# A change to a kernel

A Trainium2 kernel in raw Bass. Each change is traced through the code before it is run; then its result is given, and at the end why.

## The inputs

From the reference program:

~~~python
D_MODEL = 1024
BATCH = 1
SEQ = 512
DEPTH = 1
GLA_HEADS = 4
GLA_DK = 128
GLA_DV = 256
GLA_GATE_RANK = 16
GLA_GATE_NORM = 16.0
GLA_CHUNK = 64
SWA_HEADS = 16
SWA_KV_HEADS = 4
SWA_HEAD_DIM = 64
SWA_WINDOW = 128
SWA_BLOCK = 128
ROPE_THETA = 500000.0
ROPE_DIM = SWA_HEAD_DIM // 4
PEER_HEADS = 8
PEER_NKEYS = 128
PEER_EXPERTS = PEER_NKEYS * PEER_NKEYS
PEER_QDIM = 256
PEER_TOPK = 16
PEER_TOKEN_BLOCK = 128
NORM_EPS = 1e-6
GLA_KW = GLA_HEADS * GLA_DK
GLA_VW = GLA_HEADS * GLA_DV
SWA_QW = SWA_HEADS * SWA_HEAD_DIM
SWA_KVW = SWA_KV_HEADS * SWA_HEAD_DIM
IN_SPLITS = (GLA_KW, GLA_KW, GLA_VW, GLA_VW, GLA_GATE_RANK, SWA_QW, SWA_KVW, SWA_KVW, D_MODEL, D_MODEL)
IN_WIDTH = sum(IN_SPLITS)
IN_SPLIT_POINTS = tuple(int(v) for v in np.cumsum(IN_SPLITS)[:-1])
DEPTH_2 = 2
N_MIXERS = 2
GDN_K_HEADS = 8
GDN_V_HEADS = 16
GDN_HEAD_K = 128
GDN_HEAD_V = 128
GDN_CONV = 4
GDN_CHUNK = 64
GDN_QK = GDN_K_HEADS * GDN_HEAD_K
GDN_V = GDN_V_HEADS * GDN_HEAD_V
SC_CONV = 3
def setup_inputs(seed=0):
    out = dict(first_inputs(seed))
    for name, value in second_inputs(seed + 1).items():
        if name != "x":
            out[name + "_2"] = value
    return out
def setup_inputs(seed=0):
    import zlib
    import numpy as np
    out = dict(_drawn_inputs(seed))
    spreads = {}
    factors = {'gla_norm_g': 4.431,
     'q_norm_g': 8.0,
     'k_norm_g': 8.0,
     'attn_sinks': 8.0,
     'norm_ffn_g': 8.0}
    for name, (base, spread) in spreads.items():
        noise = np.random.default_rng([zlib.crc32(name.encode()), seed]).standard_normal(out[name].shape)
        drawn = base * np.exp(spread * noise) if base else spread * noise
        out[name] = __import__('jax').numpy.asarray(drawn.astype(out[name].dtype))
    for name, factor in factors.items():
        out[name] = (out[name] * factor).astype(out[name].dtype)
    return out
~~~

## The kernel

This version passes the check below. Parts that the changes do not touch are left out, as marked.

~~~python
from contextlib import ExitStack
import numpy as np
import concourse.bass as bass
from concourse import mybir
F32 = mybir.dt.float32
F32R = mybir.dt.float32r
U32 = mybir.dt.uint32
ALU = mybir.AluOpType
ACT = mybir.ActivationFunctionType
AX_X = mybir.AxisListType.X
P = 128
T = 512
NT = T // P
D = 1024
KD = D // P
EPS = 1e-6
C = 64
NCH = T // C
GLA_H, GLA_DK, GLA_DV, GLA_R = 4, 128, 256, 16
GLA_COLS = 2 * GLA_DK + 2 * GLA_DV
SWA_H, SWA_KV, HD = 16, 4, 64
# ... lines 22 to 26 left out
GDN_KH, GDN_VH = 8, 16
# ... lines 28 to 31 left out
TOP = 224 * 1024 - 128
NEG = -1e30
def mm3(pe, out, lhs, rhs, start, stop):
    (lh, ll), (rh, rl) = lhs, rhs
    pe.matmul(out, lh, rh, start=start, stop=False)
    pe.matmul(out, lh, rl, start=False, stop=False)
    return pe.matmul(out, ll, rh, start=False, stop=stop)
# ... lines 39 to 46 left out
def flat(ap):
    return ap.rearrange("p a b -> p (a b)")
class Phase:
# ... lines 50 to 58 left out
    def sb(self, name, shape, dt=F32):
        return self.ctx.enter_context(self.nc.sbuf_tensor(f"{self.tag}_{name}", shape, dt))
    def psum(self, name="ps"):
        return self.ctx.enter_context(self.nc.psum_tensor(f"{self.tag}_{name}", [P, 8, 512], F32))
    def sem(self, name):
        self.sems.append(self.nc.alloc_semaphore(f"{self.tag}_{name}"))
        return self.sems[-1]
class Ahead:
    def __init__(self, nc, tag, below, shape, src):
        size = int(np.prod(shape[1:])) * 4
        at = TOP - below * 1024
        self.raw = nc.alloc_sbuf_tensor_at(f"{tag}_first_raw", shape, F32, offset=at + 2 * size)
        self.wh = nc.alloc_sbuf_tensor_at(f"{tag}_first_wh", shape, F32R, offset=at)
        self.wl = nc.alloc_sbuf_tensor_at(f"{tag}_first_wl", shape, F32R, offset=at + size)
        self.src = src
        self.raw_in, self.w_hi, self.w_lo = (nc.alloc_semaphore(f"{tag}_first_{n}") for n in ("raw_in", "w_hi", "w_lo"))
class GlaFirst:
    def __init__(self, nc, w_dram, glr_dram):
        self.raw = nc.alloc_sbuf_tensor_at("gla_raw", [P, KD, GLA_COLS], F32, offset=TOP - 24 * 1024)
# ... lines 78 to 81 left out
        self.raw_in, self.glr_in, self.zeroed = (nc.alloc_semaphore(f"gla_first_{n}") for n in ("raw_in", "glr_in", "zeroed"))
class GateFirst:
    def __init__(self, nc, w_dram):
        shape = [P, KD, P]
        self.raw = [nc.alloc_sbuf_tensor_at(f"swa_raw{u}", shape, F32, offset=TOP - (12 - 4 * u) * 1024) for u in range(2)]
        self.wh = nc.alloc_sbuf_tensor_at("swa_wh0", shape, F32R, offset=TOP - 36 * 1024)
        self.wl = nc.alloc_sbuf_tensor_at("swa_wl0", shape, F32R, offset=TOP - 32 * 1024)
        self.src = [w_dram[f, 0][:, 0] for f in range(2)]
        self.w_in = [nc.alloc_semaphore(f"swa_first_w_in{u}") for u in range(2)]
        self.w_hi, self.w_lo, self.gate_mm = (nc.alloc_semaphore(f"swa_first_{n}") for n in ("w_hi", "w_lo", "gate_mm"))
class GdnFirst:
    def __init__(self, nc):
# ... lines 94 to 100 stand in the diff
        xn = [ph.sb(f"xn{i}", [P, D]) for i in range(2)]
        gain = ph.sb("gain", [P, D])
        ss, ms, rt, rs = (ph.sb(n, [P, NT]) for n in ("ss", "ms", "rt", "rs"))
        ps = ph.psum()
        x_in = [ph.sem(f"x_in{n}") for n in range(NT)]
        ident_in, gain_in, squared, mean_ok, root_ok, rstd_ok, scaled, turned, hi_ok, lo_ok = (
            ph.sem(n) for n in ("ident_in", "gain_in", "squared", "mean_ok", "root_ok", "rstd_ok", "scaled", "turned", "hi_ok", "lo_ok"))
        def rows(n):
            return slice(n * P, (n + 1) * P)
        def by_k(n):
            return ps[:, 2 * n:2 * n + 2, :].rearrange("p a (b c) -> p (a b) c", c=P)
        with nc.Block() as block:
            @block.sync
            def _(sp):
                for n in range(0, NT, 2):
                    sp.dma_start(x[:, n, :], x_dram[rows(n), :]).then_inc(x_in[n], 16)
                sp.dma_start(ident[:], ident_dram).then_inc(ident_in, 16)
                sp.dma_start(first.glr[:], first.glr_dram).then_inc(first.glr_in, 16)
                sp.dma_start(first.raw[:], first.w_dram).then_inc(first.raw_in, 16)
            @block.gpsimd
            def _(pool):
                pool.memset(first.gh[:].bitcast(F32), 0.0).then_inc(first.zeroed, 1)
                pool.memset(first.gl[:].bitcast(F32), 0.0).then_inc(first.zeroed, 1)
# ... lines 124 to 164 left out
def gla(nc, hh, hl, oa, ident, drams, first, nxt):
    w_dram, glr_dram, gk2_dram, bgk_dram, gain_dram, tri_dram, reset_dram = drams
    with Phase(nc, "gla") as ph:
        weights = [P, KD, GLA_COLS]
        wh = nc.alloc_sbuf_tensor_at("gla_wh", weights, F32R, offset=TOP - 72 * 1024)
        wl = nc.alloc_sbuf_tensor_at("gla_wl", weights, F32R, offset=TOP - 48 * 1024)
        raw, raw_in, gh, gl, glr, glr_in = first.raw, first.raw_in, first.gh, first.gl, first.glr, first.glr_in
# ... lines 172 to 179 left out
        reset = ph.sb("reset", [P, T])
# ... lines 181 to 194 left out
        S = ph.sb("S", [P, NCH, GLA_DV])
# ... lines 196 to 202 left out
        ps = ph.psum()
        small_in, gain_in = ph.sem("small_in"), ph.sem("gain_in")
        zeroed = ph.sem("zeroed")
# ... lines 206 to 208 left out
        w_hi, w_lo = ph.sem("w_hi"), ph.sem("w_lo")
# ... lines 210 to 251 left out
                def split(h):
                    act.wait_ge(raw_in, 16 * (h + 1))
                    act.activation(wh[:, :, QK], raw[:, :, QK], ACT.Copy).then_inc(w_hi, 1)
                    act.activation(wh[:, :, VR], raw[:, :, VR], ACT.Copy).then_inc(w_hi, 1)
# ... lines 256 to 302 left out
                def split(h, part):
                    cols = (QK, VR)[part]
                    dve.wait_ge(w_hi, 2 * h + part + 1)
                    dve.tensor_tensor(wl[:, :, cols], raw[:, :, cols], wh[:, :, cols].bitcast(F32), ALU.subtract).then_inc(w_lo, 1)
# ... lines 307 to 448 left out
def swa_heads(nc, ps, hh, hl, qT, kT, v, ident, drams, first, gates):
    w_dram, qg_dram, kg_dram, cos_dram, sin_dram = drams
    NH = GRP + 1
    with Phase(nc, "sh") as ph:
        raw = first.raw
        wh = [first.wh, ph.sb("wh1", [P, KD, SWA_COLS], F32R)]
        wl = [first.wl, ph.sb("wl1", [P, KD, SWA_COLS], F32R)]
        raw_in, w_hi, w_lo = first.raw_in, first.w_hi, first.w_lo
# ... lines 457 to 471 left out
        heads = range(SWA_KV)
# ... lines 473 to 491 left out
                def split(h):
                    act.wait_ge(raw_in, 16 * (h + 1))
                    if h >= 2:
                        act.wait_ge(proj, (h - 1) * NT)
                    act.activation(wh[h % 2][:], raw[:], ACT.Copy).then_inc(w_hi, 1)
# ... lines 497 to 585 left out
def swa_attend(nc, ps, hh, hl, qT, kT, v, ob, ga, ident, drams, first, nxt):
# ... lines 587 to 590 left out
    with Phase(nc, "swa") as ph:
# ... lines 592 to 596 left out
        raw = first.raw
        wh = [first.wh, ph.sb("wh1", [P, KD, P], F32R)]
        wl = [first.wl, ph.sb("wl1", [P, KD, P], F32R)]
        w_in, w_hi, w_lo, gate_mm = first.w_in, first.w_hi, first.w_lo, first.gate_mm
# ... lines 601 to 606 left out
        with nc.Block() as block:
# ... lines 608 to 724 left out
            def _(pe):
                def score(u):
# ... lines 727 to 730 left out
                    for s in range(GRP):
                        half = slice((s // 2) * HD, (s // 2 + 1) * HD)
# ... lines 733 to 745 left out
                ahead = gates()
# ... lines 747 to 771 left out
def merge(nc, hh, hl, oa, ob, mt, ga, w_dram, first, nxt):
    with Phase(nc, "mrg") as ph:
        raw = [first.raw, ph.sb("raw1", [P, 2, KD, P])]
        wh = [first.wh, ph.sb("wh1", [P, 2, KD, P], F32R)]
        wl = [first.wl, ph.sb("wl1", [P, 2, KD, P], F32R)]
# ... lines 777 to 779 left out
        ps = ph.psum()
        raw_in, w_hi, w_lo = [first.raw_in, ph.sem("raw_in")], [first.w_hi, ph.sem("w_hi")], [first.w_lo, ph.sem("w_lo")]
# ... lines 782 to 797 left out
                def split(j, u):
                    act.wait_ge(raw_in[u], 16 * (j + 1))
                    after(act, gemm[u], (u + 1) * j)
                    act.activation(wh[u][:], raw[u][:], ACT.Copy).then_inc(w_hi[u], 1)
# ... lines 802 to 818 left out
                def split(j, u):
                    dve.wait_ge(w_hi[u], j + 1)
                    dve.tensor_tensor(wl[u][:], raw[u][:], wh[u][:].bitcast(F32), ALU.subtract).then_inc(w_lo[u], 1)
# ... lines 822 to 851 left out
class Arena:
    def __init__(self, nc, ph, nbytes, name, start=None):
# ... lines 854 to 863 left out
    def sb(self, name, shape, dt=F32):
        at = self.here
        self.here += (int(np.prod(shape[1:])) * 4 + 31) // 32 * 32
        assert self.here <= self.end, name
        return self.nc.alloc_sbuf_tensor_at(f"{self.tag}_{name}", shape, dt, offset=at)
def project(nc, tag, src, kt, w_dram, res_dram, x, store, first, ident, hh, hl, post_dram=None, pre_dram=None, nxt=None, start=None):
    RAW, RING, LAST = 3, 5, TAIL
    post, pre = post_dram is not None, pre_dram is not None
    HALF = D // 2
    with Phase(nc, tag) as ph:
        area = Arena(nc, ph, 57 * 1024 + 512, "area", start)
        raw = [first.raw] + [area.sb(f"raw{i}", [P, D]) for i in range(1, RAW)]
        wh = [first.wh] + [area.sb(f"wh{i}", [P, D], F32R) for i in range(1, RING)]
        wl = [first.wl] + [area.sb(f"wl{i}", [P, D], F32R) for i in range(1, RING)]
# ... lines 878 to 880 left out
        ps = ph.psum()
        w_hi, w_lo = first.w_hi, first.w_lo
        raw_in = [first.raw_in] + [ph.sem(f"raw_in{i}") for i in range(1, RAW)]
# ... lines 884 to 1013 left out
def peer(nc, hh, hl, x, ident, drams, g_dram, h_dram, load, store, first_q):
# ... lines 1015 to 1018 left out
    UB, RING, Q, GT, PER = 2, 3, 4, 64, 16
# ... lines 1020 to 1035 left out
    with Phase(nc, "pe") as ph:
        u_raw = [flat(x[:])[:, i * 2048:(i + 1) * 2048].rearrange("p (k c) -> p k c", k=KD) for i in range(2)]
        split = Arena(nc, ph, 48 * 1024, "split")
# ... lines 1039 to 1052 left out
        area = Arena(nc, ph, 80 * 1024 + 640, "arena")
        iota = area.sb("iota", [P, NKEYS])
        area.keep()
        raw, wh, wl = first_q.raw, first_q.wh, first_q.wl
        raw_in, w_hi, w_lo = first_q.raw_in, first_q.w_hi, first_q.w_lo
# ... lines 1058 to 1081 left out
        first = [area.sb(f"first{u}", [P, Q, NKEYS]) for u in range(4)]
# ... lines 1083 to 1093 left out
        ps = ph.psum()
# ... lines 1095 to 1128 left out
        with nc.Block() as block:
# ... lines 1130 to 1201 left out
            def _(act):
# ... lines 1203 to 1277 left out
                def body(j):
                    for r in range(BODY):
                        t, it = j * BODY + (A_END + r), j * BODY + r
                        split_u(t + AHEAD, t + AHEAD, 16 * ((t + AHEAD) // 2 + 1))
                        for e in range(UB):
                            gelu(t, t, e, 16 * (t // 2))
                            for q in range(2 * e, 2 * e + 2):
# ... lines 1285 to 1287 left out
                                at = (r % 4) * PER + q * Q
# ... lines 1289 to 1545 left out
            def _(pe):
# ... lines 1547 to 1613 left out
                def weighed(i):
                    for r in range(2):
# ... lines 1616 to 1622 left out
                        for o in range(2 * ND):
# ... lines 1624 to 1626 left out
                            rows = slice(n * P, (n + 1) * P)
                            for e in range(UB):
                                last = mm3(pe, ps[:, (o + 4) % 8, :], (whi[r][:, e, rows], wlo[r][:, e, rows]),
# ... lines 1630 to 1635 left out
                for m in range(NT):
                    pe.wait_ge(normed, m + 1)
# ... lines 1638 to 1646 stand in the diff
        weights, at0 = [P, KD, 2 * P], (TOP - 24 * 1024, TOP - 48 * 1024)
# ... lines 1648 to 1653 stand in the diff
        one = ph.sb("one", [P, 1])
        cs = [ph.sb(f"cs{u}", [P, 2, T]) for u in range(2)]
        kqp = [ph.sb(f"kqp{u}", [P, NCH, 4, C]) for u in range(2)]
        sqq = ph.sb("sqq", [P, NCH, 2, C])
        E = [ph.sb(f"e{u}", [P, NCH, C]) for u in range(2)]
# ... lines 1659 to 1674 stand in the diff
        tmp = area[:, 2 * C * C:2 * C * C + 1024]
        DIAG = H * C + H
        def halves(first):
            both = area[:, first:first + 2 * DIAG].rearrange("p (b x) -> p b x", b=2)[:, :, 0:H * C]
            return both.rearrange("p b (r c) -> p b r c", c=C)
        ath, uth = halves(0), halves(C * C)
        LO, HI = slice(32, 48), slice(0, 16)
        grow, yrow, erow, egrow, ekrow, dlrow, reset = (area[LO, i * T:(i + 1) * T] for i in range(7))
# ... lines 1683 to 1688 left out
            return ps[:, bank + i // 4, (i % 4) * P:(i % 4 + 1) * P]
        def wide(tile, i, first):
# ... lines 1691 to 1701 stand in the diff
            return w_dram[n % KH, n // KH]
        def packed(h, field):
            return pk_dram[h][:, :, field].rearrange("i p f -> p i f")
        work = [(j + 1) * (H - 1 - j) + H for j in range(H - 1)]
        OWN = KH + 2
        room = [0] * (KH + 1) + [3] + [6] * 4 + [0] * (KH - 6)
        def low_done(eng, n):
            if n < OWN:
                eng.wait_ge(w_lo, n)
            else:
                eng.wait_ge(w_lov, n - OWN + 1)
        def share(amounts, it):
            total, sofar, mine = sum(amounts), 0, []
            for j, w in enumerate(amounts):
                if sum(room[:it]) * total <= sofar * sum(room) < sum(room[:it + 1]) * total:
# ... lines 1717 to 1722 stand in the diff
                sp.dma_start(flat(raw[0][:])[:, 0:KD * P].rearrange("p (k c) -> p k c", k=KD), ba_dram).then_inc(ba_in, 16)
                sp.dma_start(small[LO, 0:1], alog_dram).then_inc(small_in, 16)
                sp.dma_start(small[LO, 1:2], dt_dram).then_inc(small_in, 16)
                sp.dma_start(reset, reset_dram[0:GDN_VH, :]).then_inc(small_in, 16)
# ... lines 1727 to 1729 left out
                sp.dma_start(conv[:], conv_dram).then_inc(conv_in, 16)
                sp.dma_start(mask[:], mask_dram).then_inc(conv_in, 16)
                sp.wait_ge(w_lo0, 1)
                sp.dma_start(raw[0][:], source(2)).then_inc(w_in[0], 16)
                sp.wait_ge(row_v, 6)
                sp.dma_start(rows_dram[0].rearrange("a h t -> (a h) t"), grow).then_inc(rows_out, 16)
                sp.wait_ge(row_a, 6)
                sp.dma_start(rows_dram[3].rearrange("a h t -> (a h) t"), egrow).then_inc(rows_out, 16)
                sp.dma_start(rows_dram[2].rearrange("a h t -> (a h) t"), ekrow).then_inc(rows_out, 16)
                sp.dma_start(sd_dram, sdrow[LO, :]).then_inc(rows_out, 16)
                sp.dma_start(rows_dram[1].rearrange("a h t -> (a h) t"), beta).then_inc(rows_out, 16)
                sp.wait_ge(rows_out, 16 * 5)
                for rw, a, to in [(rw, a, a) for rw in range(4) for a in range(2)] + [(3, 1, 0), (3, 0, 1)]:
                    slot = rw if to == a else 4
                    sp.dma_start(R[:, slot, :, to, :], rows_dram[rw, a].rearrange("h (i w) -> h i w", w=C)).then_inc(r_in, 16)
                for a in range(2):
                    sp.dma_start(flat(E[0][:])[a * C:(a + 1) * C, :], rows_dram[0, a, 0].partition_broadcast(C)).then_inc(g_in[0], 16)
                sp.dma_start(bt[:], rows_dram[1].rearrange("a h (i w) -> (a h i) w", w=C)).then_inc(bt_in, 16)
                def keep(h):
                    b = h % 2
                    sp.wait_ge(ke_ok, h + 1)
                    for a in range(2):
                        sp.dma_start(ad_dram[a, h].rearrange("i s t -> s i t"), ke[b][a * C:(a + 1) * C, :, :]).then_inc(ke_out[b], 16)
                    sp.wait_ge(qe_ok, h + 1)
                    sp.dma_start(packed(h, GDN_AT), qe[b][:]).then_inc(qe_out[b], 16)
                    sp.wait_ge(kd_ok, h + 1)
# ... lines 1756 to 1762 stand in the diff
                        sp.dma_start(raw[(it + 3) % 2][:], source(it + 3)).then_inc(w_in[(it + 3) % 2], 16)
                    if 1 <= it <= KH:
                        keep(it - 1)
                    if it < KH:
                        sp.wait_ge(silu_ok, 4 * it + 4)
                        sp.dma_start(packed(it, GDN_QK), kqp[it % 2][:].rearrange("p i f w -> p i (f w)")).then_inc(kqp_out[it % 2], 16)
                    if it + 1 < KH:
                        b = (it + 1) % 2
                        for a in range(2):
                            sp.dma_start(flat(E[b][:])[a * C:(a + 1) * C, :],
                                         rows_dram[0, a, it + 1].partition_broadcast(C)).then_inc(g_in[b], 16)
                    if it == KH:
# ... lines 1775 to 1778 left out
                            sp.wait_ge(kqp_out[b], 16 * (KH // 2))
                        sp.dma_start(at, ad_dram.rearrange("a h i s t -> (a h i) s t")).then_inc(at_in, 16)
# ... lines 1781 to 1807 stand in the diff
                for b in range(2):
                    pool.memset(qe[b][:], 0.0).then_inc(zeroed, 1)
# ... lines 1810 to 1820 left out
                pool.wait_ge(conv_in, 32)
                pool.wait_ge(cols_ok, 1)
                pool.memset(utf, 0.0).then_inc(zeroed, 1)
                pool.wait_ge(zeroed, 3)
                pool.memset(utf[:, 0:C * C:C + 1], 1.0).then_inc(zeroed, 1)
                differ(0)
# ... lines 1827 to 1840 stand in the diff
            def _(act):
                act.wait_ge(ba_in, 16)
                act.activation(flat(bah[:]), flat(raw[0][:])[:, 0:KD * P], ACT.Copy).then_inc(ba_hi, 1)
# ... lines 1844 to 1861 left out
                def first_tap(it):
                    b, h, v = it % 2, it % KH, it // KH
                    act.wait_ge(proj, it + 1)
                    if it == 0:
                        act.wait_ge(conv_in, 32)
# ... lines 1867 to 2042 left out
            def _(pe):
# ... lines 2044 to 2069 left out
                for it in range(NB):
                    ahead = project(it + 1) if it + 1 < NB else iter(())
                    if it == KH:
# ... lines 2073 to 2077 left out
                        pe.transpose(ps[0:C, 4, 0:P], rk2[:].rearrange("p h i -> p (h i)"), ident[:]).then_inc(rho_mm, 1)
# ... lines 2079 to 2087 left out
                    if it < KH:
                        b = it % 2
                        pe.wait_ge(sq_ok, it + 1)
                        if it == 0:
                            pe.wait_ge(ones_ok, 1)
# ... lines 2093 to 2107 left out
                        for i in range(NCH):
                            last = pe.transpose(cell(6, i), wide(kqp[b], i, 1), ident[:])
# ... lines 2110 to 2115 stand in the diff
                        if m == 1:
                            pe.wait_ge(kd_ok, KH)
                            pe.wait_ge(ssk_ok, KH)
                        if m >= 2:
                            pe.wait_ge(vb_ok, m - 1)
# ... lines 2121 to 2127 stand in the diff
        pk = [ph.sb(f"pk{u}", [P, GDN_AT.start]) for u in range(NR)]
        at = [[ph.sb(f"at{u}{l}", [P, B, P]) for l in range(2)] for u in range(2)]
        ub = [first.ub] + [[ph.sb(f"ub{u}{l}", [P, B, P]) for l in range(2)] for u in range(1, 3)]
        rc, rc_in, zeroed = first.rc, first.rc_in, first.zeroed
        m1 = ph.sb("m1", [P, B, P])
        shape = [P, KD, P]
        raw = [first_z.raw, ph.sb("raw1", shape)]
        wh = [first_z.wh, ph.sb("wh1", shape, F32R)]
        wl = [first_z.wl, ph.sb("wl1", shape, F32R)]
        S = [ph.sb(f"s{l}", [P, 2, P]) for l in range(2)]
# ... lines 2138 to 2142 left out
        junk = ph.sb("junk", [P, B, P])
        gain = ph.sb("gain", [P, 1])
# ... lines 2145 to 2151 stand in the diff
            ph.sem(n) for n in ("small_in o_ok og_ok ms_ok root_ok rs_ok scaled turned joined hi_ok "
                                "lo_ok").split())
        pk_in = [ph.sem(f"pk_in{u}") for u in range(NR)]
        at_in = [[ph.sem(f"at_in{u}{l}") for l in range(2)] for u in range(2)]
        ub_in = [first.ub_in] + [[ph.sem(f"ub_in{u}{l}") for l in range(2)] for u in range(1, 3)]
        x_ok, r_ok, t_ok, vn_ok, d_ok, s_ok, q_ok, sq_ok = (
# ... lines 2158 to 2164 stand in the diff
            return pk[(2 * g + l) % NR]
        def head(l, g):
# ... lines 2167 to 2173 left out
        def bv(l):
            return ps[:, 2 + l, 0:P]
# ... lines 2176 to 2182 stand in the diff
        with nc.Block() as block:
            @block.sync
            def _(sp):
                def load(l, g):
# ... lines 2187 to 2193 left out
                    sp.dma_start(pk[q % NR][:], pk_dram[head(l, g), g % NCH][:, 0:GDN_AT.start]).then_inc(pk_in[q % NR], 16)
                def load_at(l, g):
# ... lines 2196 to 2198 left out
                    sp.dma_start(at[u][l][:], pk_dram[head(l, g), i:i + B][:, :, GDN_AT].rearrange("i p f -> p i f")).then_inc(at_in[u][l], 16)
                def load_u(l, g):
# ... lines 2201 to 2203 left out
                    else:
                        sp.wait_ge(zeroed, 2 * u + l + 3)
                    for a in range(2):
                        sp.dma_start(ub[u][l][rows[a], :, a * C:(a + 1) * C],
                                     ud_dram[a, h, i:i + B].rearrange("i c t -> c i t")).then_inc(ub_in[u][l], 16)
                def load_rc(n):
                    l, i, h = n % 2, n // 2 * B % NCH, head(n % 2, n // 2 * B)
                    sp.wait_ge(m2_mm, n - 1)
                    for a in range(2):
                        sp.dma_start(rc[l][rows[a], :, a * C:(a + 1) * C],
                                     rc_dram[a, h, i:i + B].rearrange("i c t -> c i t")).then_inc(rc_in[l], 16)
# ... lines 2215 to 2221 left out
                sp.dma_start(sd[:].rearrange("p a h i -> p (a h i)"),
                             sd_dram.rearrange("v i -> (v i)").partition_broadcast(P)).then_inc(small_in, 16)
# ... lines 2224 to 2229 left out
                for l in range(2):
                    load_u(l, B)
# ... lines 2232 to 2237 stand in the diff
                        load_z(g // 2 + 3)
# ... lines 2239 to 2244 stand in the diff
                    if g % B == 1 and 2 * B <= g + 3 < LAST:
                        for l in range(2):
                            load_at(l, g + 3)
                    if due(c, i) is not None and due(c, i) + 2 < NM:
                        load_rc(due(c, i) + 2)
                sp.wait_ge(z_lo, 2 * KH - 1)
                sp.dma_start(nxt.raw[:], nxt.src).then_inc(nxt.raw_in, 16)
            @block.gpsimd
            def _(pool):
                def finish(l, c):
                    h = 2 * c + l
                    pool.wait_ge(hi_ok, h + 1)
                    pool.tensor_tensor(ot[1][:, 2 * h:2 * h + 2, :], pt[:], ot[0][:, 2 * h:2 * h + 2, :].bitcast(F32),
                                       ALU.subtract).then_inc(lo_ok, 1)
                def split(f):
                    pool.wait_ge(z_in[f % 2], 16 * (f // 2) + 16)
                    if f >= 2:
                        pool.wait_ge(z_mm, f - 1)
                    pool.tensor_copy(wh[f % 2][:], raw[f % 2][:]).then_inc(z_hi, 1)
                    pool.wait_ge(z_hi, f + 1)
                    pool.tensor_tensor(wl[f % 2][:], raw[f % 2][:], wh[f % 2][:].bitcast(F32), ALU.subtract).then_inc(z_lo, 1)
                for u in range(1, 3):
# ... lines 2267 to 2272 stand in the diff
                    if i % 2 and g // 2 + 2 < 2 * KH:
                        split(g // 2 + 2)
# ... lines 2275 to 2277 left out
                pool.wait_ge(nxt.raw_in, 16)
                pool.tensor_copy(nxt.wh[:], nxt.raw[:]).then_inc(nxt.w_hi, 1)
                pool.wait_ge(nxt.w_hi, 1)
                pool.tensor_tensor(nxt.wl[:], nxt.raw[:], nxt.wh[:].bitcast(F32), ALU.subtract).then_inc(nxt.w_lo, 1)
# ... lines 2282 to 2284 left out
            def _(act):
# ... lines 2286 to 2312 left out
                def finish(l, c):
                    h = 2 * c + l
                    act.wait_ge(joined, 2 * h + 2)
                    act.activation(ot[0][:, 2 * h:2 * h + 2, :], pt[:], ACT.Copy).then_inc(hi_ok, 1)
                def gate(f):
# ... lines 2318 to 2320 left out
                    act.activation(gz[(f // 4) % 2][f // 2 % 2][:, f % 2, :], ps[:, BZ + f % 2, :], ACT.Silu).then_inc(z_sb, 1)
                def corner(n):
# ... lines 2323 to 2325 left out
                    else:
                        act.wait_ge(zeroed, 9)
# ... lines 2328 to 2333 left out
                for g in range(LAST):
                    c, i = g // NCH, g % NCH
                    if due(c, i) is not None:
                        corner(due(c, i))
# ... lines 2338 to 2345 left out
                    if g % B == B - 1:
                        square(0, g)
# ... lines 2348 to 2353 stand in the diff
                finish(0, STEPS - 1)
                finish(1, STEPS - 1)
            @block.vector
            def _(dve):
                def rest(l, g):
# ... lines 2359 to 2362 left out
                    for a in range(2):
                        last = dve.scalar_tensor_tensor(r[l][rows[a], :], bx(l, a)[rows[a], :], gcols[rows[a], 0, h, i:i + 1],
# ... lines 2365 to 2460 left out
                for l in range(2):
                    for half in range(2):
                        join(l, STEPS - 1, half)
            @block.tensor
            def _(pe):
                def project():
                    for f in range(2 * KH):
                        pe.wait_ge(z_hi, f + 1)
# ... lines 2469 to 2475 stand in the diff
                                last.then_inc(z_mm, 1)
                            yield
                ahead = project()
                def corner(n, joins):
                    pe.wait_ge(rc_in[n % 2], 32 * (n // 2) + 32)
# ... lines 2481 to 2484 left out
                    for j in range(B):
                        last = pe.matmul(ps[:, BT, j * P:(j + 1) * P], rc[n % 2][:, j, :], rc[n % 2][:, j, :], start=True, stop=True)
# ... lines 2487 to 2521 left out
                def within(l, g):
                    u = (g // B) % 2
                    pe.wait_ge(at_in[u][l], 16 * (g // (2 * B)) + 16)
# ... lines 2525 to 2529 left out
                def turn(l, c, half):
                    pe.wait_ge(scaled, 2 * c + l + 1)
                    pe.wait_ge(merged, min(4 * (c + 1) + 5 + l, NM))
                    if 4 * c + 2 * l + half:
                        pe.wait_ge(joined, 4 * c + 2 * l + half)
                    for j in range(B):
                        last = pe.transpose(ps[:, BT, j * P:(j + 1) * P], og[c % 2][l][:, half * B + j, :], ident[:])
                    last.then_inc(turned, 1)
                for n in range(2):
                    corner(n, 0)
                    next(ahead)
                    next(ahead)
                    merge(n)
                for g in range(LAST):
                    c, i = g // NCH, g % NCH
                    n = due(c, i)
# ... lines 2546 to 2556 stand in the diff
                        turn(0, c - 1, i - 3)
                    if c and i in (6, 7):
                        turn(1, c - 1, i - 6)
# ... lines 2560 to 2571 stand in the diff
                    for half in range(2):
                        turn(l, STEPS - 1, half)
def short_conv(nc, hh, hl, ot, drams, first, nxt):
    w_dram, conv_dram = drams
    N = SC_TILES
    with Phase(nc, "sc") as ph:
        raw = [first.raw, ph.sb("raw1", [P, KD, 2 * P])]
        wh = [first.wh, ph.sb("wh1", [P, KD, 2 * P], F32R)]
        wl = [first.wl, ph.sb("wl1", [P, KD, 2 * P], F32R)]
# ... lines 2581 to 2587 left out
        ps = ph.psum()
        conv_in, zeroed, cg_ok, cu_ok, tap, sz_ok, y_ok, yz_ok, hi_ok, lo_ok = (
            ph.sem(n) for n in ("conv_in", "zeroed", "cg_ok", "cu_ok", "tap", "sz_ok", "y_ok", "yz_ok", "hi_ok", "lo_ok"))
        raw_in, w_hi, w_lo = [first.raw_in, ph.sem("raw_in")], [first.w_hi, ph.sem("w_hi")], [first.w_lo, ph.sem("w_lo")]
        gemm = [ph.sem(f"gemm{i}") for i in range(2)]
        with nc.Block() as block:
            @block.sync
            def _(sp):
                def step(j):
                    for i in range(2):
# ... lines 2598 to 2601 left out
                        sp.dma_start(raw[i][:], w_dram[j, i]).then_inc(raw_in[i], 16)
# ... lines 2603 to 2609 left out
                def split(j, i):
                    act.wait_ge(raw_in[i], 16 * (j + 1))
                    after(act, gemm[i], 2 * j)
                    act.activation(wh[i][:], raw[i][:], ACT.Copy).then_inc(w_hi[i], 1)
# ... lines 2614 to 2632 left out
            def _(dve):
                def split(j, i):
                    dve.wait_ge(w_hi[i], j + 1)
                    dve.tensor_tensor(wl[i][:], raw[i][:], wh[i][:].bitcast(F32), ALU.subtract).then_inc(w_lo[i], 1)
                def step(j):
# ... lines 2638 to 2658 left out
                    dve.tensor_tensor(ot[1][:, j, :], yz[:], ot[0][:, j, :].bitcast(F32), ALU.subtract).then_inc(lo_ok, 1)
                dve.memset(cu[:, 0:2], 0.0).then_inc(zeroed, 1)
                dve.wait_ge(zeroed, 1)
                dve.wait_ge(conv_in, 16)
# ... lines 2663 to 2665 left out
            def _(pe):
                def step(j):
                    for i in range(2):
# ... lines 2669 to 2671 left out
                        for half in range(2):
                            for k in range(KD):
                                cols = slice(half * P, (half + 1) * P)
                                last = mm3(pe, ps[:, 2 * i + half, :], (wh[i][:, k, cols], wl[i][:, k, cols]),
# ... lines 2676 to 2678 left out
def second_block(nc, sb, ident, hh, hl, a, x2_dram, gdn_drams, out):
    rows_dram, sd_dram, ad_dram, ud_dram, rc_dram, pk_dram = gdn_drams
    gb_first = GdnFirst(nc)
    z_first = Ahead(nc, "z", 12, [P, KD, P], a["gdn_w"][0, 2][:, :, 0:P])
    go_first = Ahead(nc, "go", 12, [P, D], a["gdn_wo"][0])
    sc_first = Ahead(nc, "sc", 36, [P, KD, 2 * P], a["sc_w"][0, 0])
# ... lines 2685 to 2694 stand in the diff
        short_conv(nc, hh, hl, ot, (a["sc_w"], a["sc_conv"]), sc_first, so_first)
        project(nc, "so", ot, 2 * KD, a["sc_wo"], None, xo, out, so_first, ident, hh, hl, a["post_gain1"])
def program(nc, a, out):
    x1_dram = nc.dram_tensor("x1_scratch", (T, D), F32, kind="Internal").ap()
    x2_dram = nc.dram_tensor("x2_scratch", (T, D), F32, kind="Internal").ap()
    gdn_drams = [nc.dram_tensor(f"{n}_scratch", shape, F32, kind="Internal").ap()
                 for n, shape in (("rows", (4, 2, GDN_KH, T)), ("sd", (GDN_VH, NCH)), ("ad", (2, GDN_KH, NCH, C, C)),
                                  ("ud", (2, GDN_KH, NCH, C, C)), ("rc", (2, GDN_KH, NCH, C, C)),
                                  ("pk", (GDN_KH, NCH, P, GDN_F)))]
    g_dram = nc.dram_tensor("gate_scratch", (PEER_DENSE * P // 64, NKEYS, NKEYS, 64), F32, kind="Internal").ap()
    h_dram = nc.dram_tensor("hidden_scratch", (NKEYS // 2, P, 2 * PEER_DENSE * P), F32, kind="Internal").ap()
    with ExitStack() as top:
        def sb(name, shape, dt=F32, ctx=top):
            return ctx.enter_context(nc.sbuf_tensor(name, shape, dt))
        ident = sb("ident", [P, P])
        hh = sb("hh", [P, KD, T], F32R)
        hl = sb("hl", [P, KD, T], F32R)
# ... lines 2712 to 2749 left out
def laid_out(i):
# ... lines 2751 to 2763 left out
    a["reset"] = np.tile((ar(T) % C != 0).astype(np.float32), (P, 1))
# ... lines 2765 to 2824 left out
~~~

## The check

Each version is built for the chip and then run in the instruction-level simulator with its race detector on. The run must end, and the outputs must be finite and agree with the reference within bounds. A version can fail by a data race, a semaphore race, a deadlock, NaN or inf, wrong values, a read of memory that it has not written, or a refusal by the build. The simulator fills memory that was never written with NaN and refuses most reads of bytes that still belong to an earlier tile. The race detector takes semaphore waits and drains, with what follows from them, as order. Queue order serves between TensorE's matmuls and transposes, except in the row-tile case below; on another engine it does not order a compute instruction's write after an earlier compute instruction's read, whatever the distance. It also counts as data races, when nothing orders them, two engines on one PSUM bank and 32-partition quadrant, reads included; two matmuls from different row tiles of one tiling mode into one bank and quadrant; and two Pool instructions in which different Q7 cores both read or both write the same 16 partitions, the cores being counted from each operand's start partition. A wait on an engine's compute instruction covers its earlier compute instructions. Most reads of SBUF or PSUM bytes last written under another tensor's name are refused, padding included.

## Change 1, to the kernel above

~~~diff
--- before.py
+++ after.py
@@ -94,7 +94,7 @@
         shape = [P, 4, P]
         self.rc = [nc.alloc_sbuf_tensor_at(f"gb_rc{l}", shape, F32, offset=TOP - (20 - 2 * l) * 1024) for l in range(2)]
         self.ub = [nc.alloc_sbuf_tensor_at(f"gb_ub0{l}", shape, F32, offset=TOP - (16 - 2 * l) * 1024) for l in range(2)]
-        self.zeroed = nc.alloc_semaphore("gb_first_zeroed")
+        self.zeroed, self.kept, self.rest_out = (nc.alloc_semaphore(f"gb_first_{n}") for n in ("zeroed", "kept", "rest_out"))
         self.rc_in, self.ub_in = ([nc.alloc_semaphore(f"gb_first_{n}{l}") for l in range(2)] for n in ("rc_in", "ub_in"))
 def norm_streamed(nc, x, x_dram, gain_dram, ident, ident_dram, hh, hl, first):
     with Phase(nc, "n1") as ph:
@@ -1638,9 +1638,12 @@
                     for k in range(KD):
                         last = pe.transpose(ps[:, BANKS[m] + k // 4, k % 4 * P:(k % 4 + 1) * P], xn[m % 2][:, k * P:(k + 1) * P], ident[:])
                     last.then_inc(back, 1)
-GDN_F = 640
+GDN_F, GDN_BZ, GDN_Z0 = 640, 5, 4
 GDN_QK, GDN_KD, GDN_VB, GDN_AT = (slice(a, b) for a, b in ((0, 256), (256, 384), (384, 512), (512, 640)))
-def gdn_front(nc, hh, hl, ident, gcols, rows_dram, sd_dram, ad_dram, ud_dram, rc_dram, pk_dram, drams, first, first_z):
+def store_blocks(sp, dram, tile, a, heads, signal):
+    rows = slice((a * GDN_KH + heads.start) * NCH, (a * GDN_KH + heads.stop) * NCH)
+    sp.dma_start(dram[a, heads].rearrange("h i c t -> (h i) (c t)"), tile[rows, :]).then_inc(signal, 16)
+def gdn_front(nc, ps, hh, hl, ident, gcols, rows_dram, sd_dram, ad_dram, ud_dram, rc_dram, pk_dram, drams, first, first_z, ot_end):
     w_dram, ba_dram, conv_dram, alog_dram, dt_dram, reset_dram, mask_dram = drams
     KH, NB, H = GDN_KH, 2 * GDN_KH, C // 2
     with Phase(nc, "gf") as ph:
@@ -1648,6 +1651,9 @@
         wh = [nc.alloc_sbuf_tensor_at(f"gf_wh{u}", weights, F32R, offset=at0[u]) for u in range(2)]
         wl = [nc.alloc_sbuf_tensor_at(f"gf_wl{u}", weights, F32R, offset=at0[u] + 8 * 1024) for u in range(2)]
         raw = [nc.alloc_sbuf_tensor_at(f"gf_raw{u}", weights, F32, offset=at0[u] + 16 * 1024) for u in range(2)]
+        area = ph.sb("area", [P, 2 * C * C + 1536])
+        vb = [ph.sb(f"vb{u}", [P, NCH, P]) for u in range(2)]
+        assert nc.sbuf_base <= ot_end
         bah, bal = (ph.sb(n, [P, KD, P], F32R) for n in ("bah", "bal"))
         conv = ph.sb("conv", [P, KH, 4, 4])
         mask = ph.sb("mask", [P, C])
@@ -1659,16 +1665,13 @@
         ke = [ph.sb(f"ke{u}", [P, NCH, C]) for u in range(2)]
         qe = [ph.sb(f"qe{u}", [P, NCH, P]) for u in range(2)]
         kd = [ph.sb(f"kd{u}", [P, NCH, P]) for u in range(2)]
-        vb = [ph.sb(f"vb{u}", [P, NCH, P]) for u in range(2)]
         junk = ph.sb("junk", [P, NCH, P])
-        area = ph.sb("area", [P, 2 * C * C + 1536])
         small = ph.sb("small", [P, 4])
         sdrow = ph.sb("sdrow", [P, NCH])
         cols = ph.sb("cols", [P, 5, KH, NCH])
         ssk, ssq, rk2, rq2, rk, bcol, tcol = (ph.sb(n, [P, KH, NCH]) for n in ("ssk", "ssq", "rk2", "rq2", "rk", "bcol", "tcol"))
         rr = ph.sb("rr", [P, P])
         rt, bt, br = (ph.sb(n, [P, C]) for n in ("rt", "bt", "br"))
-        ps = ph.psum()
         at = area[:, 0:C * C].rearrange("p (s t) -> p s t", s=C)
         utf = area[:, C * C:2 * C * C]
         ut = utf.rearrange("p (c i) -> p c i", c=C)
@@ -1691,11 +1694,11 @@
             return tile[:, i, first:first + 2, :].rearrange("p f w -> p (f w)")
         (small_in, ba_in, ba_hi, ba_lo, logits, row_v, row_a, rows_out, r_in, turned, cols_ok, w_hi, w_lo, proj, tap0, tap,
          silu_ok, sq_ok, ss_mm, ssq_ok, kk_ok, ktr_ok, dif, dd_ok, e_ok, ke_ok, qe_ok, kd_ok, ssk_ok, vtr_ok, vb_ok, zeroed,
-         ones_ok, at_in, bt_in, rt_in, rho_v, rho_a, rho_mm, rr_ok, scaled, elim, u_out, row_v2, conv_in, w_lo0, w_lov, turned_u, kept_u, cleared) = (
+         ones_ok, at_in, bt_in, rt_in, rho_v, rho_a, rho_mm, rr_ok, scaled, elim, u_out, rc_out, row_v2, conv_in, w_lo0, w_lov, turned_u, kept_u, cleared) = (
             ph.sem(n) for n in ("small_in ba_in ba_hi ba_lo logits row_v row_a rows_out r_in turned cols_ok w_hi w_lo proj tap0 "
                                 "tap silu_ok sq_ok ss_mm ssq_ok kk_ok ktr_ok dif dd_ok e_ok ke_ok qe_ok kd_ok ssk_ok vtr_ok "
                                 "vb_ok zeroed ones_ok at_in bt_in rt_in rho_v rho_a rho_mm rr_ok scaled elim "
-                                "u_out row_v2 conv_in w_lo0 w_lov turned_u kept_u cleared").split())
+                                "u_out rc_out row_v2 conv_in w_lo0 w_lov turned_u kept_u cleared").split())
         w_in, g_in, kqp_out, ke_out, qe_out, kd_out, vb_out = (
             [ph.sem(f"{n}{u}") for u in range(2)] for n in "w_in g_in kqp_out ke_out qe_out kd_out vb_out".split())
         def source(n):
@@ -1717,6 +1720,7 @@
                     mine.append(j)
                 sofar += w
             return mine
+        first.at, first.ut = flat(at), utf
         with nc.Block() as block:
             @block.sync
             def _(sp):
@@ -1756,7 +1760,12 @@
                     sp.dma_start(packed(h, GDN_KD), kd[b][:]).then_inc(kd_out[b], 16)
                 def keep_v(m):
                     sp.wait_ge(vb_ok, m + 1)
-                    sp.dma_start(packed(m, GDN_VB), vb[m % 2][:]).then_inc(vb_out[m % 2], 16)
+                    sp.dma_start(packed(m, GDN_VB), vb[m % 2][:]).then_inc(vb_out[m % 2] if m < KH - 2 else first.kept, 16)
+                def load_first(dram, tiles, signals):
+                    for l in range(2):
+                        for a in range(2):
+                            half = slice(a * C, (a + 1) * C)
+                            sp.dma_start(tiles[l][half, :, half], dram[a, l, 0:4].rearrange("i c t -> c i t")).then_inc(signals[l], 16)
                 for it in range(NB):
                     if it + 3 < NB:
                         low_done(sp, it + 1)
@@ -1781,27 +1790,29 @@
                         sp.wait_ge(rr_ok, 1)
                         for a in range(2):
                             sp.dma_start(rt[a * C:(a + 1) * C, :], rr[0:C, a * C:(a + 1) * C]).then_inc(rt_in, 16)
+                    if it == KH + 5:
+                        low_done(sp, NB - 2)
+                        sp.dma_start(first_z.raw[:], first_z.src).then_inc(first_z.raw_in, 16)
+                    if it == KH + 6:
+                        sp.wait_ge(elim, 2 * (H - 1))
+                        sp.wait_ge(turned_u, 1)
+                        sp.wait_ge(kept_u, 1)
+                        sp.wait_ge(cleared, 1)
+                        for a in range(2):
+                            store_blocks(sp, rc_dram, flat(at), a, slice(0, 2), rc_out)
+                        for a in range(2):
+                            store_blocks(sp, ud_dram, utf, a, slice(0, 2), u_out)
                     if it > KH:
                         keep_v(it - KH - 1)
                     if it == KH + 6:
-                        sp.wait_ge(elim, 2 * (H - 1))
-                        sp.dma_start(ud_dram.rearrange("a h i c t -> (a h i) (c t)"), utf).then_inc(u_out, 16)
-                        sp.wait_ge(turned_u, 1)
-                        sp.wait_ge(kept_u, 1)
-                        sp.wait_ge(cleared, 1)
-                        sp.dma_start(rc_dram.rearrange("a h i c t -> (a h i) (c t)"), flat(at)).then_inc(u_out, 16)
-                low_done(sp, NB - 2)
-                sp.dma_start(first_z.raw[:], first_z.src).then_inc(first_z.raw_in, 16)
-                sp.wait_ge(u_out, 32)
-                sp.wait_ge(first.zeroed, 4)
-                for l in range(2):
-                    for a in range(2):
-                        half = slice(a * C, (a + 1) * C)
-                        sp.dma_start(first.rc[l][half, :, half], rc_dram[a, l, 0:4].rearrange("i c t -> c i t")).then_inc(first.rc_in[l], 16)
-                        sp.dma_start(first.ub[l][half, :, half], ud_dram[a, l, 0:4].rearrange("i c t -> c i t")).then_inc(first.ub_in[l], 16)
+                        sp.wait_ge(first.zeroed, 4)
+                        sp.wait_ge(rc_out, 32)
+                        load_first(rc_dram, first.rc, first.rc_in)
+                        sp.wait_ge(u_out, 32)
+                        load_first(ud_dram, first.ub, first.ub_in)
                 keep_v(KH - 1)
                 for b in range(2):
-                    sp.wait_ge(vb_out[b], 16 * (KH // 2))
+                    sp.wait_ge(vb_out[b], 16 * (KH // 2 - 1))
             @block.gpsimd
             def _(pool):
                 pool.memset(one[:], 1.0).then_inc(ones_ok, 1)
@@ -1827,14 +1838,14 @@
                 for it in range(1, KH):
                     low(it + 2)
                     differ(it)
-                pool.wait_ge(elim, 2 * (H - 1))
-                pool.memset(at[:, H:C, H:C], 0.0).then_inc(cleared, 1)
                 pool.wait_ge(proj, NB - 1)
                 for l in range(2):
                     pool.memset(first.ub[l][:], 0.0).then_inc(first.zeroed, 1)
                     pool.memset(first.rc[l][:], 0.0).then_inc(first.zeroed, 1)
                 pool.wait_ge(first_z.raw_in, 16)
                 pool.tensor_copy(first_z.wh[:], first_z.raw[:]).then_inc(first_z.w_hi, 1)
+                pool.wait_ge(elim, 2 * (H - 1))
+                pool.memset(at[:, H:C, H:C], 0.0).then_inc(cleared, 1)
                 pool.wait_ge(first_z.w_hi, 1)
                 pool.tensor_tensor(first_z.wl[:], first_z.raw[:], first_z.wh[:].bitcast(F32), ALU.subtract).then_inc(first_z.w_lo, 1)
             @block.scalar
@@ -2110,6 +2121,12 @@
                         last.then_inc(ktr_ok, 1)
                     else:
                         m = it - KH
+                        if m == KH - 1:
+                            pe.wait_ge(first_z.w_hi, 1)
+                            pe.wait_ge(first_z.w_lo, 1)
+                            pe.wait_ge(vb_ok, KH - 1)
+                            for k in range(GDN_Z0):
+                                mm3(pe, ps[:, GDN_BZ, :], (first_z.wh[:, k, :], first_z.wl[:, k, :]), (hh[:, k, :], hl[:, k, :]), k == 0, False)
                         pe.wait_ge(silu_ok, 4 * KH + m + 1)
                         if m == 0:
                             pe.wait_ge(rr_ok, 1)
@@ -2121,7 +2138,7 @@
                         for i in range(NCH):
                             last = pe.transpose(cell(4 + 2 * (m % 2), i), wide(kqp[it % 2], i, 0), ident[:])
                         last.then_inc(vtr_ok, 1)
-def gdn_back(nc, hh, hl, ot, ident, gcols, sd_dram, ud_dram, rc_dram, pk_dram, drams, first, first_z, nxt):
+def gdn_back(nc, ps, hh, hl, ot, ident, gcols, sd_dram, ud_dram, rc_dram, pk_dram, drams, first, first_z, nxt):
     w_dram, gain_dram = drams
     KH, NR, STEPS, B, H = GDN_KH, 6, GDN_KH // 2, 4, C // 2
     with Phase(nc, "gb") as ph:
@@ -2145,7 +2162,6 @@
         sd = ph.sb("sd", [P, 2, KH, NCH])
         ss = ph.sb("ss", [P, 2, 2, NCH])
         ms, rt, rs = (ph.sb(n, [P, 2, NCH]) for n in ("ms", "rt", "rs"))
-        ps = ph.psum()
         z_hi, z_lo, z_in = first_z.w_hi, first_z.w_lo, [first_z.raw_in, ph.sem("z_in")]
         z_mm, z_sb, m1_mm, m1_ok, m2_mm, merged = (ph.sem(n) for n in "z_mm z_sb m1_mm m1_ok m2_mm merged".split())
         (small_in, o_ok, og_ok, ms_ok, root_ok, rs_ok, scaled, turned, joined, hi_ok, lo_ok) = (
@@ -2158,7 +2174,7 @@
             [ph.sem(f"{n}{l}") for l in range(2)] for n in "x_ok r_ok t_ok vn_ok d_ok s_ok q_ok sq_ok".split())
         NS, LAST = NCH - 1, STEPS * NCH
         full = [P, NCH, P]
-        BO, BZ, BT = 4, 5, 7
+        BO, BZ, BT = 4, GDN_BZ, 7
         NM = 4 * STEPS
         rows = (slice(0, C), slice(C, P))
         def slot(l, g):
@@ -2176,7 +2192,7 @@
         def bd(l, a):
             return ps[:, 2 + l - 2 * a, (1 + a) * P:(2 + a) * P]
         def due(c, i):
-            n = {0: 4 * c + 2, 1: 4 * c + 3, 2: 4 * c + 4, 5: 4 * c + 5}.get(i, NM)
+            n = {(0 if c else 1): 4 * c + 2, (1 if c else 2): 4 * c + 3, (2 if c else 4): 4 * c + 4, 5: 4 * c + 5}.get(i, NM)
             return n if n < NM else None
         def by_block(tile):
             return tile.rearrange("p (j w) -> p j w", w=P)
@@ -2232,6 +2248,7 @@
                     load_rc(2 + l)
                     load_at(l, B)
                 load_z(2)
+                sp.wait_ge(first.kept, 32)
                 for g in range(LAST):
                     c, i = g // NCH, g % NCH
                     if i % 2 and g // 2 + 3 < 2 * KH:
@@ -2239,6 +2256,8 @@
                     if g + 3 < LAST:
                         load(0, g + 3)
                         load(1, g + 3)
+                    if g == 1:
+                        sp.wait_ge(first.rest_out, 16 * 4)
                     if g % B == 1 and 2 * B <= g + 7 < LAST:
                         for l in range(2):
                             load_u(l, g + 7)
@@ -2267,6 +2286,9 @@
                     for l in range(2):
                         pool.memset(ub[u][l][:], 0.0).then_inc(zeroed, 1)
                 pool.memset(m1[:], 0.0).then_inc(zeroed, 1)
+                for a in range(2):
+                    store_blocks(pool, rc_dram, first.at, a, slice(2, KH), first.rest_out)
+                    store_blocks(pool, ud_dram, first.ut, a, slice(2, KH), first.rest_out)
                 split(1)
                 for g in range(LAST):
                     c, i = g // NCH, g % NCH
@@ -2348,6 +2370,9 @@
                     if c and i == 1:
                         root(c - 1)
                     if c and i in (5, 7):
+                        if c == 1 and i == 5:
+                            act.wait_ge(first.rest_out, 16 * 4)
+                            act.wait_ge(first.kept, 32)
                         finish(i // 7, c - 1)
                 square(1, LAST - 1)
                 root(STEPS - 1)
@@ -2469,7 +2494,7 @@
                         pe.wait_ge(z_lo, f + 1)
                         if f >= 2:
                             pe.wait_ge(z_sb, f - 1)
-                        for k in range(KD):
+                        for k in range(GDN_Z0 if f == 0 else 0, KD):
                             last = mm3(pe, ps[:, BZ + f % 2, :], (wh[f % 2][:, k, :], wl[f % 2][:, k, :]), (hh[:, k, :], hl[:, k, :]),
                                        k == 0, k == KD - 1)
                             if k == KD - 1:
@@ -2546,11 +2571,12 @@
                     if n is not None:
                         corner(n, 4 * max(c - 1, 0) + (2 if c and i == 5 else 0))
                     carry(0, g)
-                    next(ahead, None)
                     if g:
+                        next(ahead, None)
                         spread(1, g - 1)
                     solve(0, g)
-                    next(ahead, None)
+                    if g:
+                        next(ahead, None)
                     if n is not None:
                         merge(n)
                     if c and i in (3, 4):
@@ -2560,12 +2586,14 @@
                     if g and g % B == 0:
                         within(1, g - 1)
                     carry(1, g)
-                    next(ahead, None)
+                    if g:
+                        next(ahead, None)
                     spread(0, g)
                     solve(1, g)
                     if g % B == B - 1:
                         within(0, g)
-                    next(ahead, None)
+                    if g:
+                        next(ahead, None)
                 spread(1, LAST - 1)
                 within(1, LAST - 1)
                 for l in range(2):
@@ -2685,10 +2713,12 @@
     so_first = Ahead(nc, "so", 12, [P, D], a["sc_wo"][0])
     with ExitStack() as o:
         gcols = sb("gcols", [P, 4, GDN_KH, NCH], F32, o)
-        gdn_front(nc, hh, hl, ident, gcols, rows_dram, sd_dram, ad_dram, ud_dram, rc_dram, pk_dram,
-                  [a[n] for n in ("gdn_w", "gdn_ba", "gdn_conv", "a_log", "dt_bias", "reset", "gdn_mask")], gb_first, z_first)
-        ot = (sb("oth", [P, 2 * KD, T], F32R, o), sb("otl", [P, 2 * KD, T], F32R, o))
-        gdn_back(nc, hh, hl, ot, ident, gcols, sd_dram, ud_dram, rc_dram, pk_dram, (a["gdn_w"], a["gdn_gain"]), gb_first, z_first, go_first)
+        with nc.psum_tensor("gdn_ps", [P, 8, 512], F32) as ps:
+            gdn_front(nc, ps, hh, hl, ident, gcols, rows_dram, sd_dram, ad_dram, ud_dram, rc_dram, pk_dram,
+                      [a[n] for n in ("gdn_w", "gdn_ba", "gdn_conv", "a_log", "dt_bias", "reset", "gdn_mask")], gb_first, z_first,
+                  nc.sbuf_base + 4 * KD * T * 4)
+            ot = (sb("oth", [P, 2 * KD, T], F32R, o), sb("otl", [P, 2 * KD, T], F32R, o))
+            gdn_back(nc, ps, hh, hl, ot, ident, gcols, sd_dram, ud_dram, rc_dram, pk_dram, (a["gdn_w"], a["gdn_gain"]), gb_first, z_first, go_first)
         xo = sb("x3", [P, NT, D], F32, o)
         project(nc, "go", ot, 2 * KD, a["gdn_wo"], x2_dram, xo, None, go_first, ident, hh, hl,
                 a["post_gain0"], a["pre_gain1"], sc_first)
~~~

### Trace

1. The diff, in order.
- GdnFirst: semaphores `kept` and `rest_out` are added.
- `GDN_BZ, GDN_Z0 = 5, 4`, helper `store_blocks`, and a new signature for `gdn_front`.
- gf SBUF: `area` and `vb` move to the front of the phase, with an assert against `ot_end`. `ps` becomes a parameter.
- gf semaphores: `rc_out` is added, and `first.at` and `first.ut` are published.
- gf sync: `keep_v` signals `first.kept` for m = 6, 7; `load_first` is added; the z load moves to it = 13; the rc/ud stores cover heads 0 and 1 only.
- gf Pool: the `cleared` memset moves after the first z copy.
- gf PE: at m = 7, four k-steps of z tile 0 go into bank 5.
- gb: shared `ps`, new `due` for c = 0, sync waits on `kept` and `rest_out`, Pool stores for heads 2..7, ACT waits before `finish`, z project from k = 4, no `next(ahead)` at g = 0.
- second_block: one PSUM tensor spans both phases.

2. Does `area` plus `vb` fit under `ot`? `area` is (8192+1536)*4 = 38912 bytes per partition. Two `vb` are 2*8*128*4 = 8192. The sum is 47104. `ot_end` is the base before the phase plus 4*8*512*4 = 65536. The two `ot` tiles are 32768 each and are allocated at that same base, after `gcols`. The assert holds with about 18 KiB to spare, and the remaining gb tiles start above `ot`. The move adds no bytes to gf.

3. Is `area` or `vb` overwritten while DMAs still read it in gb? The only overlying tiles are `ot`. ACT's `finish` writes `ot[0]`, first called at c = 1, i = 5, where `act.wait_ge(first.rest_out, 16 * 4)` and `act.wait_ge(first.kept, 32)` precede it. Pool's `finish` writes `ot[1]` after `pool.wait_ge(hi_ok, h + 1)`, so it inherits both. Four stores of 16 give 64 and two `keep_v` give 32, so both are full counts. The bytes read were last written under `area` and `vb`, and the reads use those same names.

4. `store_blocks` indices. With a = 1, heads 2..8, rows are (8+2)*8 = 80 to 128: 48 partitions of 4096 floats. The DRAM side `h i c t -> (h i) (c t)` is 6*8 = 48 by 4096. With heads 0..2, the rows are 0..16 and 64..80. Together the slices cover 128 rows once. A plain fp32 DMA is legal from SP and from Pool.

5. `vb_out` counts. m = 0..5 give three increments per parity, 48. The end wait is `16 * (KH // 2 - 1)` = 48. A reuse of `vb[1]` for m = 7 needs m = 1, 3, 5 stored, which is also 48. The reuse wait itself is in lines left out.

6. Can SP at it = 13 block on `low_done(sp, 14)`? It waits for `w_lov` >= 5. Weights 14 were requested at it = 11. The low half of 14 must precede project(14), and vb(6) needs that projection. keep_v(4), issued after the wait, is needed only by vb(6), so there is no cycle. The target, TOP-4 KiB up, overlaps the top of raw[0] (TOP-8 KiB up), whose last source is n = 14. That tile's high and low readers are complete.

7. SP at it = 14 waits for `cleared`. Pool first waits for `proj` >= 15, that is project(14), run ahead in PE's it = 13. It then waits for `first_z.raw_in`, issued at it = 13, and then for `elim`. None needs keep_v(5). The memsets of rc/ub at TOP-20..-12 KiB overlap wh[0] and wl[0], both free after project(14). `first_z.wh` at TOP-12 KiB and `wl` at TOP-8 KiB are covered by the same wait.

8. `turned_u` and `kept_u` are now awaited before keep_v(5), which vb(7) needs. Could their producers sit behind vb(7)? Their lines are left out. The printed part shows no such dependence, and `room` ends elimination at it = 13. This stays a residual risk.

9. PE at m = 7 waits for `w_hi`, `w_lo` and `vb_ok` >= 7. Pool's `w_lo` follows `elim` and `cleared`, neither needing PE's m = 7. `vb_ok` = 7 is vb(6), whose buffer needs keep_v(4), issued at it = 13. SP does not hold it back. No cycle is printed.

10. Bank 5 after that: m = 6 used cells at 4+0, banks 4 and 5, and vb(6) has read them by `vb_ok` 7. m = 7 uses banks 6 and 7. The first z matmul has start true, the rest false. In gb, `for k in range(GDN_Z0 if f == 0 else 0, KD)` gives k = 4..7 with `k == 0` false, so they add where the written bits are set, as the Trainium skill's PSUM page states. No printed gb instruction touches bank 5 before it, and `BZ` = 5 in both phases under one tensor name. Where `turned_u` puts its transpose is left out.

11. Generator count. f = 0 now yields 4 times and the others 8: 4+15*8 = 124. The four initial `next(ahead)` finish f = 0. Each g from 1 takes four, so f = 1 runs in g = 1, 2 and f = 15 ends at g = 30. Before, f = 0 took four initial plus four at g = 0, so f = 1 began at g = 1 too. The pacing of z after g = 0 is unchanged. The later direct `next(ahead)` calls have a default.

12. New `due`. c = 0: i = 1, 2, 4, 5 give n = 2, 3, 4, 5; c >= 1: 0, 1, 2, 5 as before. n = 2 and 3 are steps 4..7 and are merged by g = 2. n = 4 and 5 are steps 8..11 and are merged by g = 5. `ub` slot 2 for them is requested at g = 1. `load_rc(4)` at g = 1 waits for `m2_mm` >= 3, merge(2) at PE's g = 1, whose rc was preloaded. `load_rc(6)` at g = 4 waits for merge(4) in g = 4, whose rc came at g = 1. Loads for steps through 7 are already out. At c = 1, `turn(0, 0, ..)` wants `merged` >= 9, met by n = 8 at i = 2; `turn(1, 0, ..)` wants 10, met at i = 5.

13. Do heads 2..7 of rc and ud get read before they are stored? The first such reads are `load_u(l, 8)` and `load_rc(4)`, both in g = 1 after `sp.wait_ge(first.rest_out, 16 * 4)`. The earlier `load_u(l, B)` and `load_rc(2 + l)` read heads 0 and 1, steps 4..7, covered by `rc_out` 32 and `u_out` 32 in gf. Packed heads 6 and 7 are read from about g = 21 on, long after `sp.wait_ge(first.kept, 32)`.

14. Is the source of the Pool stores complete? SP in gf waits for `elim`, `turned_u`, `kept_u` and `cleared` before its own stores. Pool's stores come in gb's block, after the phase boundary. `load_first` waits for `first.zeroed` 4 before writing the diagonal halves, and its increments per tile remain 32.

15. Weighing: no printed line gives a fault. The riskiest access is ACT's write of `ot` over the `area` bytes that Pool's stores still read, closed by `act.wait_ge(first.rest_out, 16 * 4)`. The bank 5 accumulation across the phases comes next, guarded by `vb_ok` 7. What remains is the unseen placement of `turned_u` and `kept_u`, which could give a hang or a clash on bank 5. The forecast is a pass.

Verdict before the run: it passes the check (chance of passing: 77 in 100).

### Result

The version passed the check. It also gave the right result on a Trainium2 chip.

## Why change 1 passed

A near version failed with a data race:

~~~text
RaceCondition: Single-core race (core 0)
READ(ud_scratch) without proper synchronization with prior op WRITE(ud_scratch) that updates gb_first_rest_out to 32, but this READ only waited on gb_first_rest_out >= 0 since its last clear or decrement (66 increments before that are not counted). Both are SDMA packets (numbered per (queue, engine) ring, over the whole run, in the order their producers registered them): prior is packets on SWDGE queue 0 (qPoolDynamic) engines 0,1,2,3,4,5,6,7,8,9,10,11,12,13,14,15 (#257 on engine 0); current is packets on HWDGE queue of SP (qSPDynamicHW) engines 0,1,2,3,4,5,6,7,8,9,10,11,12,13,14,15 (#563 on e [cut]
[cut]
~~~

From that version to this one:

~~~diff
--- before.py
+++ after.py
@@ -2257,4 +2257,6 @@
                         load(0, g + 3)
                         load(1, g + 3)
+                    if g == 1:
+                        sp.wait_ge(first.rest_out, 16 * 4)
                     if g % B == 1 and 2 * B <= g + 7 < LAST:
                         for l in range(2):
@@ -2264,6 +2266,4 @@
                             load_at(l, g + 3)
                     if due(c, i) is not None and due(c, i) + 2 < NM:
-                        if due(c, i) == 2:
-                            sp.wait_ge(first.rest_out, 16 * 4)
                         load_rc(due(c, i) + 2)
                 sp.wait_ge(z_lo, 2 * KH - 1)
~~~

`gdn_front` now stores only heads 0 and 1 of `rc_dram` and `ud_dram`. Pool stores heads 2 to 7 in `gdn_back`, while SP is already loading there. The first loads of those heads come at g = 1: `load_u(l, g + 7)` takes step 8, and `load_rc(due(c, i) + 2)` takes n = 4, also step 8. Step 8 starts the second head pair, heads 2 and 3. Earlier loads stay in heads 0 and 1, which `sp.wait_ge(rc_out, 32)` and `sp.wait_ge(u_out, 32)` cover.

The line that keeps this right is `sp.wait_ge(first.rest_out, 16 * 4)`, placed before `load_u`. The near version had the same wait under `if due(c, i) == 2`, directly before `load_rc`. That guarded `rc_dram` but came after `load_u` had been issued. Its message names a READ of `ud_scratch` by SP that waited on `gb_first_rest_out >= 0`, against the WRITE that raises it to 32. In Pool's order that is the second store, `ud_dram` with a = 0.

The rule is on the skill's DMA page: the same engine or queue does not order a later DMA's read after an earlier DMA's write; here the full completion count does. Four stores of 16 give 64, so the wait covers all four.

The trace in hindsight. The forecast was right. Step 13 decided it: it put `load_u(l, 8)` and `load_rc(4)` in g = 1 after the `rest_out` wait, the order the near version broke for `load_u`. Step 15 ranked ACT's write of `ot` as the riskiest access, whereas the near run shows the `ud_scratch` read to be a real one; the wait cited for `ot` does stand. Steps 5, 8 and 10 touched left-out lines: the `vb` reuse wait, and the places of `turned_u` and `kept_u`. The passing run settles the feared hang and bank 5 clash for the simulator, and the chip run gave the right result.

To carry over. When part of a scratch store moves into the next phase beside its loads, find the first load of each scratch tensor that reaches the moved part, and check that the full-count wait stands before the earliest of them in the issuing queue.
